# A change to a kernel

A Trainium2 kernel in raw Bass. Each change is traced through the code before it is run; then its result is given, and at the end why.

## The inputs

From the reference program:

~~~python
D_MODEL = 1024
BATCH = 1
SEQ = 256
DEPTH = 2
CHUNK = 64
Q_BLOCK = 128
N_MIXERS = 3
EPS = 1e-6
RET_HEADS = 4
RET_DK = D_MODEL
RET_DV = 2 * D_MODEL
RET_HK = RET_DK // RET_HEADS
RET_HV = RET_DV // RET_HEADS
RET_IN = 2 * RET_DK + 2 * RET_DV
ROPE_BASE = 10000.0
FOX_HEADS = 16
FOX_HD = 64
FOX_W = FOX_HEADS * FOX_HD
FOX_IN = 4 * FOX_W + FOX_HEADS
FOX_FORGET_BIAS = 2.0
GLA_HEADS = 4
GLA_DK = D_MODEL // 2
GLA_DV = D_MODEL
GLA_HK = GLA_DK // GLA_HEADS
GLA_HV = GLA_DV // GLA_HEADS
GLA_RANK = 16
GLA_TAU = 16.0
GLA_IN = 2 * GLA_DK + 2 * GLA_DV + GLA_RANK
MAX_POS_OFFSET = 100000
DEPTH_2 = 1
ATTN_WIDTH = D_MODEL // 2
ATTN_HEADS = 8
ATTN_HEAD_DIM = ATTN_WIDTH // ATTN_HEADS
DILATED_PAIRS = ((128, 1), (512, 4), (2048, 16))
ATTN_BLOCK = 128
ROPE_THETA = 10000.0
HGRN_WIDTH = D_MODEL - ATTN_WIDTH
HGRN_EXPAND = 128
HGRN_HEADS = HGRN_WIDTH // HGRN_EXPAND
HGRN_CHUNK = 16
MIX_WIDTH = ATTN_WIDTH + HGRN_WIDTH
NORM_EPS = 1e-6
_drawn_inputs = setup_inputs
def setup_inputs(seed=0):
    out = dict(first_inputs(seed))
    for name, value in second_inputs(seed + 1).items():
        if name != "x":
            out[name + "_2"] = value
    return out
def setup_inputs(seed=0):
    import zlib
    import numpy as np
    out = dict(_drawn_inputs(seed))
    spreads = {}
    factors = {'norm_g': 4.666,
     'fox_b_f': 3.889,
     'fox_q_gain': 8.0,
     'fox_k_gain': 8.0,
     'final_g': 4.754,
     'norm1_w_2': 4.29,
     'hgrn_norm_w_2': 6.869,
     'norm2_w_2': 4.286,
     'final_norm_w_2': 2.716}
    for name, (base, spread) in spreads.items():
        noise = np.random.default_rng([zlib.crc32(name.encode()), seed]).standard_normal(out[name].shape)
        drawn = base * np.exp(spread * noise) if base else spread * noise
        out[name] = __import__('jax').numpy.asarray(drawn.astype(out[name].dtype))
    for name, factor in factors.items():
        out[name] = (out[name] * factor).astype(out[name].dtype)
    return out
~~~

## The kernel

This version passes the check below. Parts that the changes do not touch are left out, as marked.

~~~python
from contextlib import ExitStack
import concourse.bass as bass
import numpy as np
from concourse import mybir
P = 128
D = 1024
S = 256
EPS = 1e-6
FF = 2816
NEG = -1.0e30
F32 = mybir.dt.float32
F32R = mybir.dt.float32r
# ... lines 13 to 18 left out
C_ID, C_TRI, C_INV, C_MD, C_MO, C_CT, C_CS, C_DEC = 0, 128, 256, 384, 512, 640, 1024, 1152
C_LVL = C_DEC + 1536
C_END = C_LVL + 8 * 128
def constants():
    t = np.zeros((P, C_END), np.float32)
    i = np.arange(P)
    row, col = i[:, None], i[None, :]
# ... lines 26 to 50 left out
    for n in range(7):
        m = 1 << n
        t[:, C_LVL + 128 * (n + 1):C_LVL + 128 * (n + 2)] = (
            (row // (2 * m) == col // (2 * m)) & (row // m % 2 == 0) & (col // m % 2 == 1))
# ... lines 55 to 64 left out
    def wait_ge(self, sem, n):
        if n > self.passed.get(id(sem), 0):
            self.passed[id(sem)] = n
            self.eng.wait_ge(sem, n)
# ... lines 69 to 71 left out
def weight_stream(mod_w, W0, ret_w_out, W1, fox_w_out, W2, w_out2, WG, w_down):
    def chunk(W, c0):
        return [("w", [(rows_of(W, c0, 512, k, 2), 0)], 512) for k in range(0, 8, 2)]
    def outer(W, nk, columns=(0, 1)):
        ks = list(range(0, nk, 2))
        front = [("w", [(rows_of(W, 512 * c, 512, k, 2), 0)], 512) for k in ks[:-2] for c in columns]
# ... lines 78 to 81 left out
    for k in range(0, 8, 2):
        out += [("w", [(rows_of(W0, 2048, 1024, k + i, 1), 0)], 1024) for i in range(2)]
        out.append(("w", [(rows_of(W0, 4096, 512, k, 2), 0)], 512))
    main = [u for c in range(4) for u in chunk(W0, 512 * c)]
    for c0 in (4096 + 512, 2048 + 1024, 4096 + 1024, 2048 + 1536, 4096 + 1536):
        main += chunk(W0, c0)
    main += outer(ret_w_out, 16, (1, 0))
# ... lines 89 to 95 stand in the diff
    for n, u in enumerate(fox):
        out.append(u)
        if n == 3:
            out.append(("f", [(rows_of(W1, 4096, 16, 0, 8), 0)], 16))
        if 4 <= n < 20 and n % 2 == 0:
            out.append(mod(1, (n - 4) // 2, 2 * D))
# ... lines 102 to 107 left out
    for k in range(0, 8, 2):
        out.append(("w", [(rows_of(WG, 2560, 256, k, 2), 0), (rows_of(WG, FF + 2560, 256, k, 2), 256)], 512))
# ... lines 110 to 115 left out
def attention_steps(n):
    out = []
    for i in range(n + 2):
        out += [("logits", i)] * (i < n) + [("flip", i - 1)] * (1 <= i <= n) + [("values", i - 2)] * (i >= 2)
# ... lines 120 to 125 stand in the diff
    with ExitStack() as ctx:
        def sb(name, shape, dt=F32):
            return ctx.enter_context(nc.sbuf_tensor(name, shape, dt))
        sig = Signals(lambda name: ctx.enter_context(nc.semaphore(name)))
# ... lines 130 to 138 left out
        idf = head[:, C_ID:C_ID + 128]
        tri = head[:, C_TRI:C_TRI + 128]
        invf = head[:, C_INV:C_INV + 128]
        ones = sb("ones", [P, P])
# ... lines 143 to 146 left out
        mbc = sb("mbc", [P, 16])
        mb1 = sb("mb1", [P, 8])
        cact = sb("cact", [P, 8])
        AB = sb("AB", [P, 2, 16])
        st = sb("st", [P, 80])
        arena = sb("arena", [P, 13888])
        rowc = sb("rowc", [8, P])
        n1f = sb("n1f", [P, 8])
        lbs = sb("lbs", [P, 2, 4])
        posi = sb("posi", [P, 2], I32)
        posf = sb("posf", [P, 2])
        gains = sb("gains", [66, 2])
# ... lines 159 to 161 left out
        G = [ctx.enter_context(nc.psum_tensor(f"G{i}", [P, 512], F32)) for i in range(4)]
        T = [ctx.enter_context(nc.psum_tensor(f"T{i}", [P, 512], F32)) for i in range(4)]
        Z = G + T
# ... lines 165 to 167 left out
        def col(t, k):
            return t[:, k:k + 1]
        g_col = cols[:, 0:16].rearrange("p (a k) -> p a k", a=2)
        n1_col, n2_col, hn_col, lb_col = cols[:, 16:24], cols[:, 24:32], cols[:, 32:36], cols[:, 36:44]
        xn0 = region(0, 2048).rearrange("p (m d) -> p m d", m=2)
        macc = region(2048, 1024).rearrange("p (r a n) -> p r a n", r=2, a=2)
        tmp_r = region(3072, 256).rearrange("p (m n) -> p m n", m=2)
        tmp_k = region(3328, 256).rearrange("p (m n) -> p m n", m=2)
        mod_in = [[(0, 32)], [(1, 32)], [(2, 32), (3, 32)], [(0, 64), (1, 64)], [(2, 64), (3, 64)]]
# ... lines 177 to 182 stand in the diff
        kT = region(2048, 2048).rearrange("p (b n) -> p b n", b=8)
        vh = region(4096, 2048).rearrange("p (a m n) -> p a m n", a=2, m=2)
        rot = region(8192, 1024).rearrange("p (r n) -> p r n", r=2)
        qr = region(6144, 1024).rearrange("p (r n) -> p r n", r=2)
        on = region(7168, 2048).rearrange("p (a m n) -> p a m n", a=2, m=2)
# ... lines 188 to 238 left out
        bank_of = {}
# ... lines 240 to 247 left out
        def _(e):
# ... lines 249 to 255 left out
            def bank(name, sem, n, hold=False):
                while at[0] % 4 in held:
                    at[0] += 1
                i = at[0] % 4
                at[0] += 1
                if ring[i] is not None:
                    on_.wait_ge(*ring[i])
                ring[i] = (sem, n)
                bank_of[name] = i
                if hold:
                    held.add(i)
                return T[i]
            def products(u, m, accs, a0, first, last):
# ... lines 269 to 272 left out
                for k in range(2):
# ... lines 274 to 280 left out
                    done = e.matmul(o, al, wh, start=False, stop=last and k == 1)
# ... lines 282 to 287 left out
            def unit(u, accs, a0, first, last):
                for m in range(2):
                    products(u, m, accs, a0, first, last)
            def freed(b, m, name, n):
                g_free[2 * b + m] = (sig[name], n)
            def transposes(t, tiles, name):
# ... lines 294 to 305 stand in the diff
            e.transpose(t[:, 0:P], rows[:, :], idf).then_inc(sig["rows_turned"], 1)
            turns = [0]
            def x_turn(src, k0, m):
                n = turns[0]
                turns[0] += 1
                t = bank(("x", n), sig["x_act"], 2 * SPLIT_ORDER.index(n) + 2)
# ... lines 312 to 317 left out
            def turn_x0(k):
                on_.wait_ge(sig["xn"], 2 if k < 4 else 4)
# ... lines 320 to 344 stand in the diff
                        o = G[2 * c + m][:, :]
                        e.matmul(o, ah, wh, start=k == 0, stop=False)
                        e.matmul(o, ah, wl, start=False, stop=False)
                        done = e.matmul(o, al, wh, start=False, stop=k == 7)
# ... lines 349 to 359 stand in the diff
                if k:
                    rows_unit(u, k)
                rows_unit(u + 1, k + 1)
# ... lines 363 to 366 left out
                if k < 6:
                    shift_scale(2 + k // 2)
# ... lines 369 to 373 left out
            def turn_qk(n):
                on_.wait_ge(sig["rope"], 4 * n + 4)
                t = bank(("qk", n), sig["qk"], n + 1)
                transposes(t, [qr[:, n % 2, i * P:(i + 1) * P] for i in range(4)], "qk_turned")
            def scores(h):
                on_.wait_ge(sig["qk"], 6 + 2 * (h // 2))
                t = bank(("scores", h), sig["ST"], h + 1)
# ... lines 381 to 396 left out
                for m in range(2):
                    freed(b, m, "rope", 4 * (2 * c + m) + 2)
# ... lines 399 to 407 stand in the diff
            def left(tiles, slot, sem, n):
                on_.wait_ge(sig[sem], n)
                i = lefts[0] = lefts[0] + 1
                t = bank(("left", i), sig["left_lo"], i)
                transposes(t, tiles, "left_turned")
# ... lines 413 to 415 left out
            def left_on(h, k):
                left([on[:, h % 2, m, (k + i) * P:(k + i + 1) * P] for i in range(2) for m in range(2)],
                     8 + 4 * h + k, "gated", 2 * h + 2)
            def after_ss(part):
                if part == 0:
                    on_.wait_ge(sig["used"], SS1 + 1)
                    bank("ss1", sig["mod1"], 2)
                t = T[bank_of["ss1"]]
                for j in range(4 * part, 4 * part + 4):
                    d = e.matmul(t[:, j:j + 1], acc[:, j * P:(j + 1) * P], ones[:, 0:1], start=True, stop=True)
                if part == 3:
                    d.then_inc(sig["cols1"], 1)
            def gate_rows(layer, item, sums):
                on_.wait_ge(sig["used"], item + 1)
                for n in range(2):
                    t = bank(("gate", layer, n), sig["gate"], 2 * layer + n + 1)
                    e.matmul(t[:, :], ones[:, :], sums[:, 512 * n:512 * n + 512], start=True, stop=True).then_inc(sig["gate_rows"], 1)
            def chunk_of(b, name, h, between):
# ... lines 434 to 441 stand in the diff
                        f(*a)
                for m in range(2):
                    freed(b, m, name, 2 * h + m + 1)
            chunk_of(0, "sg", 1, [[(weigh, 0)], [(turn_qk, 6)], [(turn_qk, 7)], [(scores, 2)]])
            chunk_of(1, "vh", 2, [[(scores, 3)], [(weigh, 1)], [(left_on, 0, 0)], [(left_on, 0, 2)]])
            chunk_of(0, "sg", 2, [[(weigh, 2)], [(left_on, 1, 0)], [(left_on, 1, 2)], []])
            chunk_of(1, "vh", 3, [[], [], [(left_on, 2, 0)], [(left_on, 2, 2)]])
# ... lines 449 to 454 stand in the diff
                u += 1
                if n < 2:
# ... lines 457 to 467 left out
            t = bank("warm", sig["warm"], 1)
            for n in range(32):
                d = e.transpose(t[:, 0:P], idf, idf)
# ... lines 471 to 473 left out
            def turn_heads(n):
                c, m = n // 2, n % 2
                on_.wait_ge(sig["aug"], (4, 6)[n] if n < 2 else 3 * n + 3)
                for hh in range(2):
                    t = bank(("heads", n, hh), sig["heads"], 2 * n + hh + 1)
                    for i in range(4):
                        d = e.transpose(t[0:66, i * P:(i + 1) * P], aug[:, m, 4 * hh + i, :], idf)
                    d.then_inc(sig["heads_turned"], 1)
            def cumulate():
                on_.wait_ge(sig["log_f"], 2)
                on_.wait_ge(sig["small_in"], 64)
                t = bank("cum", sig["cum"], 1)
                e.matmul(t[:, 0:16], tri, fz[:, 2, 0:16], start=True, stop=True)
                e.matmul(t[:, 16:32], ones[:, :], fz[:, 2, 0:16], start=True, stop=False)
# ... lines 488 to 534 left out
            def attention(name, groups, lhs, rhs, values, parts, off_mask, vdone, qkdone):
# ... lines 536 to 562 left out
                def weighted(g):
                    h0, m, hs = groups[g]
                    first, last = g == 0 or groups[g - 1][:2] != (h0, m), g + 1 == len(groups) or groups[g + 1][:2] != (h0, m)
# ... lines 566 to 822 left out
        def _(e):
# ... lines 824 to 826 left out
            def tt(o, a, b, op, name):
                e.tensor_tensor(o, a, b, op).then_inc(sig[name], 1)
            def ts(o, a, s1, s2, op0, op1, name):
                if op1 is None:
                    e.tensor_scalar(o, a, s1, None, op0).then_inc(sig[name], 1)
                else:
                    e.tensor_scalar(o, a, s1, s2, op0, op1).then_inc(sig[name], 1)
            def stt(o, a, s, b, op0, op1, name):
                e.scalar_tensor_tensor(out=o, in0=a, scalar=s, in1=b, op0=op0, op1=op1).then_inc(sig[name], 1)
            def copy(o, a, name):
                e.tensor_copy(o, a).then_inc(sig[name], 1)
            done = [0]
            sums = {}
            def item():
# ... lines 841 to 844 left out
                if it[0] == "f":
                    on_.wait_ge(sig["narrow_hi"], 1)
                    tt(ahi[:, 29, P:2 * P], raw_tile(n), ahi[:, 29, 0:P].bitcast(F32), ALU.subtract, "used")
                    return
                if it[0] == "w":
                    j = unit_of[n] % NH
                    on_.wait_ge(sig["hi"], unit_of[n] + 1)
                    tt(wlo[:, j, :], raw_tile(n), whi[:, j, :].bitcast(F32), ALU.subtract, "used")
                    return
                _, _, _, layer, k, c0 = it
                kind = (layer, c0 >= 2 * D)
                o = acc[:, c0:c0 + D] if kind != (1, True) else gate[:, 1, :]
                if kind not in sums:
                    on_.wait_ge(sig["acc_in"], 48 if kind == (1, True) else 32)
                sums[kind] = n + 1
                on_.wait_ge(sig["used"], n)
                stt(o, raw_tile(n), col(cact, k), o, ALU.mult, ALU.add, "used")
            def ring_to(u):
                while done[0] <= item_of[u]:
                    item()
            def root(o, ss, n, name, at_, act_name, act_n):
                ts(o, ss, 1.0 / n, EPS, ALU.mult, ALU.add, name)
                on_.wait_ge(sig[act_name], act_n)
                e.reciprocal(o, o).then_inc(sig[name], 1)
            mod_n = [0]
# ... lines 870 to 931 stand in the diff
                p = SPLIT_ORDER.index(n)
                ms = slice(m * P, m * P + P)
                for z in range(2):
                    on_.wait_ge(sig["x_act"], 2 * p + z + 1)
                    copy(ahi[:, slot + k0 + 2 * z:slot + k0 + 2 * z + 2, ms], stage[:, (2 * p + z) % 4, :, :], "x_split")
                for z in range(2):
                    b = slot + k0 + 2 * z
                    on_.wait_ge(sig["x_split"], 4 * p + 1 + z)
                    tt(alo[:, b:b + 2, ms], stage[:, (2 * p + z) % 4, :, :], ahi[:, b:b + 2, ms].bitcast(F32), ALU.subtract, "x_split")
            stage1 = acc[:, 2048:3072].rearrange("p (z n s) -> p z n s", z=4, n=2)
            def rope(n, src):
# ... lines 943 to 948 left out
                tt(A, s, bc(cs[:, 0, m, None, :], P, 4, P), ALU.mult, "rope")
                tt(B, s, bc(cs[:, 1, m, None, :], P, 4, P), ALU.mult, "rope")
# ... lines 951 to 955 left out
                tt(o[:, :, 0, :], A4[:, :, 0, :], B4[:, :, 1, :], ALU.subtract, "rope")
                tt(o[:, :, 1, :], B4[:, :, 0, :], A4[:, :, 1, :], ALU.add, "rope")
            def angles(part):
                BIG, PI = 12582912.0, 3.1415925
                if part == 0:
                    on_.wait_ge(sig["small_in"], 64)
                    copy(posf[:, :], posi[:, :], "posf")
                    on_.wait_ge(sig["small_in"], 64)
                    on_.wait_ge(sig["posf"], 1)
                    for m in range(2):
                        ts(tmp_r[:, m, :], invf, posf[:, m:m + 1], None, ALU.mult, None, "angle")
                    on_.wait_ge(sig["angle"], 2)
                    ts(tmp_k, tmp_r, 1.0 / (2 * np.pi), BIG, ALU.mult, ALU.add, "angle")
                    on_.wait_ge(sig["angle"], 3)
                    ts(tmp_k, tmp_k, BIG, None, ALU.subtract, None, "angle")
                elif part == 1:
                    for i, step in enumerate((6.28125, 1014 * 2.0 ** -19, 2 * np.pi - 6.28125 - 1014 * 2.0 ** -19)):
                        on_.wait_ge(sig["angle"], 4 + i)
                        stt(tmp_r, tmp_k, -step, tmp_r, ALU.mult, ALU.add, "angle")
                else:
                    on_.wait_ge(sig["angle"], 7)
                    ts(tmp_k, tmp_r, np.pi / 2, -2 * np.pi, ALU.is_gt, ALU.mult, "angle")
                    on_.wait_ge(sig["angle"], 8)
                    stt(tmp_k, tmp_r, np.pi / 2, tmp_k, ALU.add, ALU.add, "angle")
                    on_.wait_ge(sig["angle"], 9)
                    ts(tmp_r, tmp_r, PI, -PI, ALU.min, ALU.max, "angle")
                    ts(tmp_k, tmp_k, PI, -PI, ALU.min, ALU.max, "angle")
            def scored(h):
                on_.wait_ge(sig["dec_in"], 16)
                on_.wait_ge(sig["scores"], h + 1)
                tt(ST[:, h, :], T[bank_of["scores", h]][:, 0:384], dec[:, h, :], ALU.mult, "ST")
            u = 12
            for c in range(4):
                for k in range(4):
# ... lines 990 to 993 left out
                    elif c == 3 and k >= 2:
                        scored(k - 2)
                on_.wait_ge(sig["g"], done_at[u - 1, 1])
# ... lines 997 to 1002 stand in the diff
                    mv = st[:, 20 + 2 * m:22 + 2 * m]
                    at_ = 10 * h + 3 * m
                    on_.wait_ge(sig["weigh"], 2 * h + m + 1)
                    e.bn_stats(s6, t[:, :]).then_inc(sig["weigh_dve"], 1)
                    on_.wait_ge(sig["weigh_dve"], at_ + 1)
                    e.bn_aggr(mv, s6).then_inc(sig["weigh_dve"], 1)
# ... lines 1009 to 1021 stand in the diff
                t2 = T[bank_of["left", i]][:, :].rearrange("p (k n) -> p k n", k=2)
                on_.wait_ge(sig["left_hi"], i)
                tt(alo[:, slot:slot + 2, :], t2, ahi[:, slot:slot + 2, :].bitcast(F32), ALU.subtract, "left_lo")
            def after_ss():
                on_.wait_ge(sig["cols1"], 1)
                t = T[bank_of["ss1"]]
                copy(AB[:, 1, 8:16], t[:, 0:8], "mod1")
                stt(AB[:, 1, 0:8], t[:, 8:16], 1.0, g_col[:, 1, :], ALU.add, ALU.mult, "mod1")
# ... lines 1030 to 1048 stand in the diff
            def add_gated(i, c, m, b, layer, res, same):
                cs_ = slice(512 * c, 512 * c + 512)
                y = res[:, m, :]
# ... lines 1052 to 1054 left out
                tt(y, G[2 * c + m][:, :], gate[:, layer, cs_], ALU.mult, f"res{b}")
                on_.wait_ge(sig[f"res{b}"], 2 * i + 1)
                tt(x[:, m, cs_], x[:, m, cs_], y, ALU.add, f"res{b}")
            def rms_of(m, b, act_n):
                r = st[:, 72 + m:73 + m]
                tt(r, st[:, 64 + 2 * m:65 + 2 * m], st[:, 65 + 2 * m:66 + 2 * m], ALU.add, f"rms{b}")
# ... lines 1061 to 1066 stand in the diff
                    left_low(20 + 2 * n)
            ring_to(u + 2)
            u_out = {0: u + 1, 1: u + 3}
# ... lines 1070 to 1076 left out
            ts(xn1[:, 0, :], x[:, 0, :], col(st, 72), None, ALU.mult, None, "xn1")
# ... lines 1078 to 1084 left out
            ts(xn1[:, 1, :], x[:, 1, :], col(st, 73), None, ALU.mult, None, "xn1")
# ... lines 1086 to 1089 left out
            def head_norm(n):
# ... lines 1091 to 1095 left out
                tt(aug[:, m, :, 0:64], G[2 * (c % 2) + m][:, :].rearrange("p (h n) -> p h n", h=8),
# ... lines 1097 to 1107 left out
            def head_rms(c):
                for m in range(2):
                    on_.wait_ge(sig["head_sq"], 2 * c + m + 1)
                    e.tensor_reduce(st[:, 24 + 8 * m:32 + 8 * m], PBf[:, m, :].rearrange("p (h n) -> p h n", h=8), AX.X, ALU.add).then_inc(sig["head_rms"], 1)
# ... lines 1112 to 1145 left out
            def attention(name, groups, PT, out_):
# ... lines 1147 to 1166 left out
                def weighted(g):
                    h0, m, _ = groups[g]
# ... lines 1169 to 1381 left out
            e.tensor_reduce(s8, TM[0].rearrange("p (h n) -> p h n", h=8), AX.X, ALU.add).then_inc(sig["hg_norm"], 1)
# ... lines 1383 to 1426 left out
            def hidden(c, w, ups, first):
                for m in range(2):
                    on_.wait_ge(sig["silu"], 2 * c + m + 1)
                    on_.wait_ge(sig["left_turned"], left_of_hid(c - 2))
# ... lines 1431 to 1482 left out
        def _(e):
            on_ = Once(e)
            def act(o, a, f, name=None, scale=1.0, bias=0.0, accum=None):
                if accum is not None:
                    d = e.activation(o, a, f, scale=scale, bias=bias, accum_out=accum)
                elif f == ACT.Copy:
                    d = e.activation(o, a, f, scale=scale)
                else:
                    d = e.activation(o, a, f, scale=scale, bias=bias)
                if name:
                    d.then_inc(sig[name], 1)
            done = [0]
            def ring_to(u):
                while done[0] <= item_of[u]:
                    n = done[0]
                    done[0] += 1
                    if items[n][0] == "mod":
                        continue
                    on_.wait_ge(sig[f"raw{n % NR}"], landed[n])
                    if items[n][0] == "f":
                        act(ahi[:, 29, 0:P], raw_tile(n), ACT.Copy, "narrow_hi")
                        continue
                    v = unit_of[n]
                    if v >= NH:
                        on_.wait_ge(sig["g"], done_at[v - NH, 1])
                    act(whi[:, v % NH, :], raw_tile(n), ACT.Copy, "hi")
            def x_act(n, stage, k0, f, scale, shift=None):
                p = SPLIT_ORDER.index(n)
                t = T[bank_of["x", n]]
                on_.wait_ge(sig["x_turned"], n + 1)
                for z in range(2):
                    on_.wait_ge(sig["x_split"], 4 * (p - 2) + 3 + z)
                    for i in range(2):
                        k = 2 * z + i
                        act(stage[:, (2 * p + z) % 4, i, :], t[:, k * P:(k + 1) * P], f, "x_act" if i else None,
                            scale=scale(k0 + k), bias=shift(k0 + k) if shift else 0.0)
            def sqrt_table():
                on_.wait_ge(sig["filled"], 2)
                act(spare[:, 0:1], ones[:, 0:1], ACT.Sqrt)
            lefts = [0]
            def left_high(slot):
                i = lefts[0] = lefts[0] + 1
                on_.wait_ge(sig["left_turned"], i)
                act(ahi[:, slot:slot + 2, :], T[bank_of["left", i]][:, :].rearrange("p (k n) -> p k n", k=2), ACT.Copy, "left_hi")
            e.dma_start(head[:, 0:128], consts[:, 0:128]).then_inc(sig["id_in"], 16)
# ... lines 1528 to 1534 stand in the diff
            on_.wait_ge(sig["rms"], 1)
            act(st[:, 0:2], st[:, 0:2], ACT.Sqrt, "rms_act")
            def normal(k0):
                on_.wait_ge(sig["rms"], 2)
                for m in range(2):
                    act(xn0[:, m, k0 * P:(k0 + 4) * P], x[:, m, k0 * P:(k0 + 4) * P], ACT.Copy, "xn", scale=col(st, m))
            def x0_high(k):
                on_.wait_ge(sig["x0_turned"], k + 1)
                on_.wait_ge(sig["mod0"], 2 * k + 2)
                on_.wait_ge(sig["x0"], k - 3)
                act(stage0[:, k % 4, :], T[2 + k % 2][:, 0:256], ACT.Identity, "h_in", scale=col(AB[:, 0, :], k), bias=col(AB[:, 0, :], 8 + k))
                on_.wait_ge(sig["h_in"], k + 1)
                act(ahi[:, k, :], stage0[:, k % 4, :], ACT.Copy, "h_hi")
            normal(0)
            ring_to(0)
            x0_high(0)
            normal(4)
# ... lines 1552 to 1562 stand in the diff
                ring_to(3 * k // 2 + 2)
            ring_to(12)
            def mod_scale(layer):
                return lambda k: col(AB[:, layer, :], k)
            def mod_shift(layer):
                return lambda k: col(AB[:, layer, :], 8 + k)
            stage1 = acc[:, 2048:3072].rearrange("p (z n s) -> p z n s", z=4, n=2)
            def values_of(h, c, b):
                on_.wait_ge(sig["g"], c)
                on_.wait_ge(sig["weigh"], 2 * h - 2)
                for m in range(2):
                    act(vh[:, h % 2, m, :], G[2 * b + m][:, :], ACT.Copy, "vh")
            def gates_of(h, banks):
                for m in range(2):
                    on_.wait_ge(sig["gated"], 2 * h + m - 1)
# ... lines 1578 to 1582 left out
            gates_of(0, T[0:2])
            ring_to(14)
            e.dma_start(dec, consts[:, C_DEC:C_DEC + 1536].rearrange("p (h n) -> p h n", h=4)).then_inc(sig["dec_in"], 16)
            def turned_qk(n):
# ... lines 1587 to 1590 left out
                act(o[:, 4 * (c % 2):4 * (c % 2) + 4, m * P:(m + 1) * P], T[bank_of["qk", n]][:, :].rearrange("p (b n) -> p b n", b=4),
                    ACT.Copy, "qk")
            u = 12
            for c in range(4):
                for k in range(4):
                    ring_to(u + 2)
                    u += 1
                    if c and k < 2:
                        turned_qk(2 * c - 2 + k)
                    elif c == 0 and k == 2:
                        on_.wait_ge(sig["rows_read"], 4)
                        act(lbs[:, 1, :], lbs[:, 0, :], ACT.Sigmoid, "lb", scale=-1.0)
                        on_.wait_ge(sig["lb"], 1)
                        act(lbs[:, 0, :], lbs[:, 0, :], ACT.Sigmoid, "lb")
# ... lines 1605 to 1608 left out
            def weigh_roots(h):
                for m in range(2):
# ... lines 1611 to 1616 stand in the diff
                    ring_to(u + 2)
                    u += 1
# ... lines 1619 to 1633 stand in the diff
                    on_.wait_ge(sig["gate_rows"], 2 * layer + n + 1)
                    act(gate[:, layer, 512 * n:512 * n + 512], T[bank_of["gate", layer, n]][:, :], ACT.Copy, "gate")
# ... lines 1636 to 1643 left out
            for n in range(12):
# ... lines 1645 to 1648 left out
                if n < 2:
                    left_high(20 + 2 * n)
            sqrt_table()
# ... lines 1652 to 1658 left out
            x_act(0, stage1, 0, ACT.Identity, mod_scale(1), mod_shift(1))
# ... lines 1660 to 1663 left out
            x_act(2, stage1, 0, ACT.Identity, mod_scale(1), mod_shift(1))
            x_act(1, stage1, 4, ACT.Identity, mod_scale(1), mod_shift(1))
            x_act(3, stage1, 4, ACT.Identity, mod_scale(1), mod_shift(1))
            def heads(n):
                c, m = n // 2, n % 2
                on_.wait_ge(sig["rows_read"], 2)
                for hh in range(2):
                    h0 = 8 * (c % 2) + 4 * hh
                    on_.wait_ge(sig["heads_turned"], 2 * n + hh + 1)
                    act((qF, kF)[c // 2][0:66, h0:h0 + 4, m * P:(m + 1) * P],
                        T[bank_of["heads", n, hh]][0:66, :].rearrange("p (h n) -> p h n", h=4), ACT.Copy, "heads",
                        scale=gains[:, c // 2:c // 2 + 1])
# ... lines 1676 to 1757 left out
            on_.wait_ge(sig["rows_read"], 3)
# ... lines 1759 to 1783 left out
            on_.wait_ge(sig["left_turned"], 12)
# ... lines 1785 to 1859 left out
            def left_high_scaled(slot, k):
                i = lefts[0] = lefts[0] + 1
                t = T[bank_of["left", i]]
                on_.wait_ge(sig["left_turned"], i)
# ... lines 1864 to 1881 left out
            for c in range(6):
                for k in range(4):
                    ring_to(u + 2)
                    u += 1
                    if c == 0 and k == 0:
                        x_act(10, stage2, 4, ACT.Copy, lambda k: col(n2_col, k))
                        x_act(11, stage2, 4, ACT.Copy, lambda k: col(n2_col, k))
                        on_.wait_ge(sig["left_turned"], 16)
# ... lines 1890 to 1926 left out
        def _(e):
# ... lines 1928 to 1932 left out
            on_.wait_ge(sig["filled"], 1)
# ... lines 1934 to 1947 left out
            e.tensor_copy(idb[:, :], idf).then_inc(sig["masks"], 1)
# ... lines 1949 to 1963 left out
            on_.wait_ge(sig["weigh"], 8)
            on_.wait_ge(sig["left_turned"], 8)
# ... lines 1966 to 1979 left out
        def _(e):
            on_ = Once(e)
            def load_mod(g):
                n, o = P * len(SUMMED[g]), mod_tile(g)
                on_.wait_ge(sig["mod0"], (0, 0, 0, 4, 8)[g])
                for part in range(len(SUMMED[g])):
                    r0, nr = 4 * part, 8 // len(SUMMED[g])
                    for a in range(2):
                        e.dma_start(o[:, a, r0:r0 + nr, :], rows_of(mod_w[0], D * a + P * SUMMED[g][0], n, r0, nr)).then_inc(sig[f"mod_in{mod_in[g][part][0]}"], 16)
# ... lines 1989 to 2008 left out
def kernel(**inputs):
# ... lines 2010 to 2013 left out
    for name in _INS:
        a = np.ascontiguousarray(inputs[name])
        arrays[f"in_{name}_dram"] = a
        args.append(nc.dram_tensor(f"in_{name}_dram", a.shape, mybir.dt.from_np(a.dtype), kind="ExternalInput").ap())
    a = constants()
    arrays["in_consts_dram"] = a
    args.append(nc.dram_tensor("in_consts_dram", a.shape, mybir.dt.from_np(a.dtype), kind="ExternalInput").ap())
    args.append(nc.dram_tensor("out_0_dram", (1, S, D), F32, kind="ExternalOutput").ap())
# ... lines 2022 to 2024 left out
~~~

## The check

Each version is built for the chip and then run in the instruction-level simulator with its race detector on. The run must end, and the outputs must be finite and agree with the reference within bounds. A version can fail by a data race, a semaphore race, a deadlock, NaN or inf, wrong values, a read of memory that it has not written, or a refusal by the build. The simulator fills memory that was never written with NaN and refuses most reads of bytes that still belong to an earlier tile.

## Change 1, to the kernel above

~~~diff
--- before.py
+++ after.py
@@ -89,7 +89,7 @@
     mods = [mod(1, k, c0) for k in range(8) for c0 in (0, D)] + [mod(0, k, 2 * D) for k in range(8)]
     after = {}
     for j in range(24):
-        after.setdefault(j * 15 // 8, []).append(mods[j])
+        after.setdefault((2 * j, 16 + 5 * (j - 8) // 2, 34 + 5 * (j - 16) // 4)[j // 8], []).append(mods[j])
     for n, u in enumerate(main):
         out += [u, *after.get(n, [])]
     fox = [u for c in range(8) for u in chunk(W1, 512 * c)]
@@ -120,6 +120,7 @@
     return out
 SPLIT_ORDER = [0, 2, 1, 3, 4, 5, 6, 7, 8, 9, 10, 11]
 SUMMED = [(0,), (1,), (2, 3), (4, 5), (6, 7)]
+VECTOR_ROWS = [0, 0, 6, 6, 6]
 def program(nc, x_in, c_in, pos_in, mod_w, mod_b, norm_g, ret_w_in, ret_w_out, fox_w_in, fox_b_f,
             fox_q_gain, fox_k_gain, fox_w_out, final_g, norm1_w, w_in2, lb_logits, hgrn_nw, w_out2,
             norm2_w, w_gate_up, w_down, final_nw, consts, out):
@@ -177,6 +178,8 @@
         def mod_tile(g):
             n = P * len(SUMMED[g])
             return region((3584, 5632, 7680, 3584, 7680)[g], 16 * n).rearrange("p (a r n) -> p a r n", a=2, r=8)
+        def sums_of(k):
+            return T[2 + k % 2][:, 256:258] if k else T[0][:, 256:258]
         stage0 = gate[:, 0, :].rearrange("p (z n) -> p z n", z=4)
         cs = gate[:, 1, 512:1024].rearrange("p (f m n) -> p f m n", f=2, m=2)
         qT = region(0, 2048).rearrange("p (b n) -> p b n", b=8)
@@ -294,12 +297,14 @@
                 for n, s in enumerate(tiles):
                     d = e.transpose(t[:, n * P:(n + 1) * P], s, idf)
                 d.then_inc(sig[name], 1)
+            def keep_warm(n):
+                for _ in range(n):
+                    e.transpose(G[2][:, 0:P], idf, idf)
             on_.wait_ge(sig["c_in"], 16)
             on_.wait_ge(sig["id_in"], 16)
             t = bank("c", sig["cact"], 1)
             e.transpose(t[:, 0:8], rowc[:, :], idf[0:8, 0:8]).then_inc(sig["c_turned"], 1)
-            for _ in range(24):
-                e.transpose(G[2][:, 0:P], idf, idf)
+            keep_warm(26)
             on_.wait_ge(sig["filled"], 1)
             on_.wait_ge(sig["rows_in"], 16 * 9)
             t = bank("rows", sig["rows_read"], 3)
@@ -320,25 +325,27 @@
                 on_.wait_ge(sig["h_in"], k - 1)
                 transposes(T[2 + k % 2], [xn0[:, m, k * P:(k + 1) * P] for m in range(2)], "x0_turned")
             def shift_scale(g):
-                raw0, sums = mod_tile(g), macc[:, g % 2, :, :]
+                raw0, sums, r0 = mod_tile(g), macc[:, g % 2, :, :], VECTOR_ROWS[g]
                 on_.wait_ge(sig["cact"], 1)
                 on_.wait_ge(sig["filled"], 2)
                 for i, n in mod_in[g]:
                     on_.wait_ge(sig[f"mod_in{i}"], n)
                 for i, k in enumerate(SUMMED[g]):
                     for a in range(2):
-                        o = T[2 + k % 2][:, 256 + a:257 + a]
-                        e.matmul(o, raw0[:, a, 7, i * P:(i + 1) * P], cact[:, 7:8], start=True, stop=False)
-                        on_.wait_ge(sig["macc"], g + 1)
-                        d = e.matmul(o, sums[:, a, i * P:(i + 1) * P], ones[:, 0:1], start=False, stop=True)
+                        o = sums_of(k)[:, a:a + 1]
+                        for r in range(r0, 8):
+                            d = e.matmul(o, raw0[:, a, r, i * P:(i + 1) * P], cact[:, r:r + 1], start=r == r0, stop=r0 == 0 and r == 7)
+                        if r0:
+                            on_.wait_ge(sig["macc"], g - 1)
+                            d = e.matmul(o, sums[:, a, i * P:(i + 1) * P], ones[:, 0:1], start=False, stop=True)
                     d.then_inc(sig["sums"], 1)
                     for m in range(2):
                         ready[k, m] = (sig["x0"], k + 1)
-            def rows_unit(u, k):
+            def rows_unit(u, k, columns=(0, 1)):
                 on_.wait_ge(sig["used"], item_of[u] + 1)
                 on_.wait_ge(*ready[k, 0])
                 j = u % NH
-                for c in range(2):
+                for c in columns:
                     wh, wl = whi[:, j, c * 512:(c + 1) * 512], wlo[:, j, c * 512:(c + 1) * 512]
                     for m in range(2):
                         ah, al = ahi[:, k, m * P:(m + 1) * P], alo[:, k, m * P:(m + 1) * P]
@@ -349,11 +356,14 @@
                     done.then_inc(sig["g"], 1)
                     products_n[0] += 1
                     done_at[u, c] = products_n[0]
+            shift_scale(0)
             turn_x0(0)
-            shift_scale(0)
             turn_x0(1)
-            rows_unit(0, 0)
+            keep_warm(14)
+            rows_unit(0, 0, (0,))
+            on_.wait_ge(sig["rows_read"], 2)
             shift_scale(1)
+            rows_unit(0, 0, (1,))
             on_.wait_ge(sig["rows_read"], 3)
             for k in range(0, 8, 2):
                 u = 3 * (k // 2)
@@ -399,9 +409,9 @@
             def weigh(h):
                 on_.wait_ge(sig["vh"], 2 * h + 2)
                 on_.wait_ge(sig["ST"], h + 1)
-                t = bank(("weigh", h, 0), sig["weigh_dve"], 10 * h + 8)
+                t = bank(("weigh", h, 0), sig["normed"], 2 * h + 1)
                 e.matmul(t[:, :], ST[:, h, 0:128], vh[:, h % 2, 0, :], start=True, stop=True).then_inc(sig["weigh"], 1)
-                t = bank(("weigh", h, 1), sig["weigh_dve"], 10 * h + 10)
+                t = bank(("weigh", h, 1), sig["normed"], 2 * h + 2)
                 e.matmul(t[:, :], ST[:, h, 128:256], vh[:, h % 2, 0, :], start=True, stop=False)
                 e.matmul(t[:, :], ST[:, h, 256:384], vh[:, h % 2, 1, :], start=False, stop=True).then_inc(sig["weigh"], 1)
             lefts = [0]
@@ -434,8 +444,6 @@
                 nonlocal u
                 accs = pair(b)
                 for k in range(4):
-                    if u + 2 in (43, 44, 45, 46):
-                        after_ss(u + 2 - 43)
                     unit(u, accs, 2 * k, k == 0, k == 3)
                     u += 1
                     for f, *a in between[k]:
@@ -449,6 +457,8 @@
             chunk_of(0, "sg", 3, [[(weigh, 3)], [], [], []])
             for n in range(12):
                 k, c = n // 2, 1 - n % 2
+                if 4 <= n < 8:
+                    after_ss(n - 4)
                 if u + 2 == 58:
                     gate_rows(0, GATE0, acc[:, 2048:3072])
                 unit(u, pair(c) if k == 0 else (2 * c, 2 * c + 1, None), 8 + 2 * k, k == 0, False)
@@ -870,62 +880,58 @@
             def mod_sums(g, r0, r1):
                 raw0, o = mod_tile(g), macc[:, g % 2, :, 0:P * len(SUMMED[g])]
                 on_.wait_ge(sig["cact"], 1)
-                on_.wait_ge(sig["sums"], (0, 0, 1, 2, 4)[g])
+                on_.wait_ge(sig["sums"], (0, 0, 0, 0, 4)[g])
                 for r in range(r0, r1):
-                    i, n = mod_in[g][r // 4 if len(SUMMED[g]) > 1 else 0]
+                    i, n = mod_in[g][r // 4]
                     on_.wait_ge(sig[f"mod_in{i}"], n)
                     on_.wait_ge(sig["mod_sum"], mod_n[0] if r else 0)
                     a = raw0[:, :, r, :]
-                    name = "macc" if r == 6 else "mod_sum"
-                    mod_n[0] += r < 6
+                    last = r == VECTOR_ROWS[g] - 1
+                    mod_n[0] += not last
                     if r == 0:
-                        ts(o, a, col(cact, 0), None, ALU.mult, None, name)
+                        ts(o, a, col(cact, 0), None, ALU.mult, None, "mod_sum")
                     else:
-                        stt(o, a, col(cact, r), o, ALU.mult, ALU.add, name)
+                        stt(o, a, col(cact, r), o, ALU.mult, ALU.add, "macc" if last else "mod_sum")
             def modulated(k):
-                t = T[2 + k % 2]
+                t = sums_of(k)
                 on_.wait_ge(sig["sums"], k + 1)
                 on_.wait_ge(sig["columns"], 3)
-                tt(AB[:, 0, 8 + k:9 + k], t[:, 256:257], mbc[:, k:k + 1], ALU.add, "mod0")
-                ts(AB[:, 0, k:k + 1], t[:, 257:258], mb1[:, k:k + 1], g_col[:, 0, k:k + 1], ALU.add, ALU.mult, "mod0")
+                tt(AB[:, 0, 8 + k:9 + k], t[:, 0:1], mbc[:, k:k + 1], ALU.add, "mod0")
+                ts(AB[:, 0, k:k + 1], t[:, 1:2], mb1[:, k:k + 1], g_col[:, 0, k:k + 1], ALU.add, ALU.mult, "mod0")
             def x0_low(k):
                 on_.wait_ge(sig["h_hi"], k + 1)
                 tt(alo[:, k, :], stage0[:, k % 4, :], ahi[:, k, :].bitcast(F32), ALU.subtract, "x0")
             on_.wait_ge(sig["sq"], 2)
             ts(st[:, 0:2], st[:, 0:2], 1.0 / D, EPS, ALU.mult, ALU.add, "rms")
-            mod_sums(0, 0, 2)
             on_.wait_ge(sig["rms_act"], 1)
             e.reciprocal(st[:, 0:2], st[:, 0:2]).then_inc(sig["rms"], 1)
-            mod_sums(0, 2, 7)
             on_.wait_ge(sig["rows_turned"], 1)
             t = T[bank_of["rows"]]
             copy(cols[:, 0:44], t[:, 8:52], "columns")
             copy(mbc[:, :], t[:, 54:70], "columns")
             ts(mb1[:, :], t[:, 62:70], 1.0, None, ALU.add, None, "columns")
+            on_.wait_ge(sig["filled"], 3)
+            copy(gains[0:64, 1:2], t[0:64, 53:54], "rows_read")
+            ts(gains[0:64, 0:1], t[0:64, 52:53], 0.125, None, ALU.mult, None, "rows_read")
+            on_.wait_ge(sig["columns"], 1)
+            tt(n1f[:, :], t[:, 70:78], n1_col, ALU.mult, "rows_read")
+            tt(lbs[:, 0, :], lb_col[:, 0:4], lb_col[:, 4:8], ALU.subtract, "rows_read")
             modulated(0)
             ring_to(0)
             x0_low(0)
-            mod_sums(1, 0, 7)
-            on_.wait_ge(sig["filled"], 3)
-            copy(gains[0:64, 1:2], t[0:64, 53:54], "rows_read")
-            ts(gains[0:64, 0:1], t[0:64, 52:53], 0.125, None, ALU.mult, None, "rows_read")
             modulated(1)
             ring_to(1)
-            tt(n1f[:, :], t[:, 70:78], n1_col, ALU.mult, "rows_read")
             x0_low(1)
-            tt(lbs[:, 0, :], lb_col[:, 0:4], lb_col[:, 4:8], ALU.subtract, "rows_read")
-            ring_to(2)
             for g in (2, 3, 4):
                 k, u = 2 * g - 2, 3 * g - 3
                 mod_sums(g, 0, 4)
-                if g > 2:
-                    ring_to(u - 1)
-                mod_sums(g, 4, 7)
+                ring_to(u - 1)
+                mod_sums(g, 4, 6)
+                ring_to(u)
                 modulated(k)
+                ring_to(u + 1)
+                x0_low(k)
                 modulated(k + 1)
-                ring_to(u)
-                x0_low(k)
-                ring_to(u + 1)
                 x0_low(k + 1)
             ring_to(11)
             def x_split(n, slot, k0, m, stage):
@@ -997,6 +1003,7 @@
                 for m in range(2):
                     rope(2 * c + m, G[2 * (c % 2) + m])
             def weighed(h):
+                on_.wait_ge(sig["normed"], 2 * h)
                 for m in range(2):
                     t = T[bank_of["weigh", h, m]]
                     s6 = st[:, 8 + 6 * m:14 + 6 * m]
@@ -1009,13 +1016,11 @@
                     on_.wait_ge(sig["weigh_dve"], at_ + 2)
                     ts(mv[:, 1:2], mv[:, 1:2], EPS, None, ALU.add, None, "weigh_dve")
                 for m in range(2):
-                    t = T[bank_of["weigh", h, m]]
                     mv = st[:, 20 + 2 * m:22 + 2 * m]
                     on_.wait_ge(sig["weigh_act"], 2 * h + m + 1)
                     e.reciprocal(mv[:, 1:2], mv[:, 1:2]).then_inc(sig["weigh_dve"], 1)
                     on_.wait_ge(sig["weigh_dve"], 10 * h + 7 + 2 * m)
-                    on_.wait_ge(sig["left_turned"], 2 * h - 2)
-                    ts(on[:, h % 2, m, :], t[:, :], mv[:, 0:1], mv[:, 1:2], ALU.subtract, ALU.mult, "weigh_dve")
+                    stt(st[:, 2 + m:3 + m], mv[:, 0:1], -1.0, mv[:, 1:2], ALU.mult, ALU.mult, "weigh_dve")
             lefts = [0]
             def left_low(slot):
                 i = lefts[0] = lefts[0] + 1
@@ -1030,19 +1035,17 @@
             def gated(h):
                 for m in range(2):
                     on_.wait_ge(sig["sg"], 2 * h + m + 1)
-                    on_.wait_ge(sig["weigh_dve"], 10 * h + 8 + 2 * m)
+                    on_.wait_ge(sig["normed"], 2 * h + m + 1)
                     tt(on[:, h % 2, m, :], on[:, h % 2, m, :], sgr[:, m, :], ALU.mult, "gated")
             def chunk_of(between):
                 nonlocal u
                 for k in range(4):
-                    if u + 2 == 46:
-                        after_ss()
                     ring_to(u + 2)
                     u += 1
                     for f, *a in between[k]:
                         f(*a)
-            chunk_of([[(weighed, 0), (gated, 0)], [], [], [(scored, 2)]])
-            chunk_of([[(scored, 3)], [(weighed, 1), (gated, 1)], [(left_low, 8)], [(left_low, 10)]])
+            chunk_of([[(weighed, 0)], [], [(gated, 0)], [(scored, 2)]])
+            chunk_of([[(scored, 3)], [(weighed, 1)], [(left_low, 8)], [(left_low, 10), (gated, 1)]])
             chunk_of([[(weighed, 2)], [(left_low, 12)], [(left_low, 14)], [(gated, 2)]])
             chunk_of([[], [], [(left_low, 16)], [(left_low, 18)]])
             chunk_of([[(weighed, 3)], [], [], [(gated, 3)]])
@@ -1061,6 +1064,8 @@
                 on_.wait_ge(sig[f"rms{b}"], 3 * m + 1)
                 root(r, r, D, f"rms{b}", 0, f"rms{b}_act", act_n)
             for n in range(12):
+                if n == 8:
+                    after_ss()
                 ring_to(u + 2)
                 u += 1
                 if n < 2:
@@ -1528,7 +1533,6 @@
             e.dma_start(rowc[:, :], c_in.rearrange("a (r n) -> (a r) n", n=P)).then_inc(sig["c_in"], 16)
             on_.wait_ge(sig["c_turned"], 1)
             act(cact[:, :], T[bank_of["c"]][:, 0:8], ACT.Silu, "cact")
-            sqrt_table()
             for m in range(2):
                 on_.wait_ge(sig[f"x_in{m}"], 16)
                 act(xn0[:, m, :], x[:, m, :], ACT.Square, "sq", accum=st[:, m:m + 1])
@@ -1552,11 +1556,7 @@
             ring_to(1)
             x0_high(1)
             ring_to(2)
-            ring_to(3)
-            x0_high(2)
-            x0_high(3)
-            ring_to(5)
-            for k in (4, 6):
+            for k in (2, 4, 6):
                 ring_to(3 * k // 2 + 1)
                 x0_high(k)
                 x0_high(k + 1)
@@ -1611,6 +1611,12 @@
                     mv = st[:, 20 + 2 * m:22 + 2 * m]
                     on_.wait_ge(sig["weigh_dve"], 10 * h + 3 * m + 3)
                     act(mv[:, 1:2], mv[:, 1:2], ACT.Sqrt, "weigh_act")
+            def normalise(h):
+                for m in range(2):
+                    on_.wait_ge(sig["weigh_dve"], 10 * h + 8 + 2 * m)
+                    on_.wait_ge(sig["left_turned"], 2 * h - 2)
+                    act(on[:, h % 2, m, :], T[bank_of["weigh", h, m]][:, :], ACT.Identity, "normed",
+                        scale=st[:, 21 + 2 * m:22 + 2 * m], bias=st[:, 2 + m:3 + m])
             def chunk_of(between):
                 nonlocal u
                 for k in range(4):
@@ -1619,15 +1625,15 @@
                     for f, *a in between[k]:
                         f(*a)
                 on_.wait_ge(sig["g"], done_at[u - 1, 1])
-            chunk_of([[(weigh_roots, 0)], [(turned_qk, 6)], [(turned_qk, 7)], []])
+            chunk_of([[(weigh_roots, 0)], [(normalise, 0), (turned_qk, 6)], [(turned_qk, 7)], []])
             gates_of(1, G[0:2])
-            chunk_of([[], [(weigh_roots, 1)], [(left_high, 8)], [(left_high, 10)]])
+            chunk_of([[], [(weigh_roots, 1)], [(normalise, 1), (left_high, 8)], [(left_high, 10)]])
             values_of(2, done_at[u - 1, 1], 1)
-            chunk_of([[(weigh_roots, 2)], [(left_high, 12)], [(left_high, 14)], []])
+            chunk_of([[(weigh_roots, 2)], [(normalise, 2), (left_high, 12)], [(left_high, 14)], []])
             gates_of(2, G[0:2])
             chunk_of([[], [], [(left_high, 16)], [(left_high, 18)]])
             values_of(3, done_at[u - 1, 1], 1)
-            chunk_of([[(weigh_roots, 3)], [], [], []])
+            chunk_of([[(weigh_roots, 3)], [(normalise, 3)], [], []])
             gates_of(3, G[0:2])
             def gate_copies(layer):
                 for n in range(2):
~~~

### Trace

1. Hunks in order:
 - Stream: positions of the 24 `mod` items among `main`.
 - `VECTOR_ROWS` and `sums_of` added; the k = 0 sums move to `T[0][:, 256:258]`.
 - PE: `keep_warm` on `G[2]`, 26 and then 14 transposes.
 - `shift_scale`: rows from `VECTOR_ROWS` on go to PE, and `macc` is used only for g ≥ 2. `rows_unit` gains `columns`; start order changes and gains a `rows_read` 2 wait.
 - `weigh` banks are released by `normed`; `after_ss` moves to n = 4..7.
 - DVE: `mod_sums` only for g ≥ 2, `modulated` reordered, `rows_read` work moved earlier.
 - DVE: `weighed` writes `st[:, 2:4]` in place of `on`; `gated` waits for `normed`; `after_ss` at n == 8.
 - ACT: early `sqrt_table` dropped, ring order changed, `normalise` added.

2. Stream. j = 0..7 gives 0,2,..,14. j = 8..15 gives 16,18,21,23,26,28,31,33. j = 16..23 gives 34,35,36,37,39,40,41,42. `main` has 16 + 20 units and then the outer ones; the PE loop over them has 12 trips, and 42 is outer index 6. All 24 positions exist and list order is kept. With main starting at unit 12, the last layer 1 sum follows unit 45 and the last gate sum follows unit 54.

3. Is `T[0]` free for the k = 0 sums? The first `bank` call, "c", takes `T[0]` if `at` starts at 0 (its line is left out), and "rows" then takes `T[1]`. ACT's read of "c" is the Silu that raises `cact`, and `shift_scale` waits `cact` 1 before writing. DVE reads `T[0]` in `modulated(0)`. The next PE writes into `T[0:2]` are the gate products (line left out), after `rows_unit(0, 0, (0,))`, which waits x0 1. That chain is `modulated(0)`, mod0 2, `x0_high(0)`, h_hi 1, `x0_low(0)`, so the read is over. "rows" in `T[1]` is covered by the `rows_read` 3 wait before the loop.

4. Accumulation flags. For g = 0, r = 0 has start and r = 7 has stop. For g = 2, r = 6 starts, r = 7 continues and the macc product stops. The a = 0 group closes before a = 1 starts. The Trainium skill's PSUM page says a start clears the bank's bits, not its data, so the closed column and the transposed x in columns 0:256 keep their values.

5. `macc` counts. The last vector row is r = 5, so each group gives five `mod_sum` and one `macc`. Row 1 waits for the count of 1, row 5 for 5; g = 3 starts from 5. PE waits g − 1 = 1, 2, 3, which matches. Group 4 reuses slot 0 after sums ≥ 4, raised when k = 2 and 3 are summed. Group 3 uses slot 1, which nobody used before.

6. Mod tiles. Tile 3 covers 3584..7680, over tiles 0 and 1. Its load waits mod0 4, which follows sums 2, PE's last read of both. It takes `mod_in0` past 32 only after PE's wait for 32. Tile 4 covers tile 2 and waits mod0 8, after `modulated(3)`, hence sums 4 and DVE's rows. The new place of `modulated(3)`, after `x0_low(2)`, only delays it.

7. Does the start order deadlock? PE: `shift_scale(0)`, two turns, unit 0 column 0 (needs x0 1 and used), rows_read 2, `shift_scale(1)`, column 1. DVE: columns, four `rows_read`, `modulated(0)`, `ring_to(0)`, `x0_low(0)`, then `modulated(1)` waiting sums 2. Each wait points backward. `filled` 3 comes from a left-out line and was already awaited in this prefix. Column 1 raises `g` to 2 and `done_at[0, 1]` is 2; `start=k == 0` overwrites the warm-up in `G[2]`.

8. First trip g = 2. DVE: `ring_to(2)`, rows 4 and 5, `ring_to(3)`, `modulated(2)`, `ring_to(4)`, `x0_low(2)`. ACT: `ring_to(4)`, `x0_high(2)`, `x0_high(3)`, `ring_to(5)`. hi 5 precedes ACT's wait on mod0 6, so there is no cycle. ACT's unit 4 may wait for an old unit's `g`; the size of `NH` is left out, but units 0 and 1 need only x0 1 and 2. For g = 4 DVE needs hi 11, and ACT runs `ring_to(10)` before `x0_high(6)`. On banks, `shift_scale(3)` follows `rows_unit(4, 3)`, which waits x0 4, so DVE and ACT have finished `T[2]` and `T[3]` for k = 2, 3.

9. DVE same-engine reads: `n1f` and `lbs` read `cols`; `columns` 1 is awaited. `modulated` awaits `columns` 3. Both gain copies wait `filled` 3.

10. `weighed` arithmetic. Increments per h are 3 + 3, then reciprocal 7, stt 8, reciprocal 9, stt 10, as before. The stt gives (mean · −1) · rstd. `act(... Identity, scale=rstd, bias=st[:, 2 + m])` gives rstd·x − mean·rstd. `st[:, 21 + 2m]` is `mv[:, 1:2]`. ACT waits 10h + 8 + 2m, after that stt. All operands are legal: PSUM in, SBUF out, [P,1] scale and bias. Columns 2 and 3 clash with none of the printed uses (0:2, 8:24, 24:40, 64:68, 72:74).

11. Reuse of `mv` and the biases: `weighed(h)` waits normed 2h, both passes of h − 1. `on[:, h % 2]` is written after left_turned 2h − 2, that is 2 for h = 2 and 4 for h = 3, both halves of h − 2 turned. `on[:, 1]` is region 8192..9216, the same words as `rot`. Is ACT's write there ordered after rope? It waits weigh_dve 18, raised by DVE after all rope work in its queue; the skill calls that queue strict FIFO, and rope's last stage reads `rot` before it. That closes.

12. Bank ring with the new release: weigh 0 takes a, b; qk 6, 7 take c, d; scores 2, 3 wait normed 1, 2; weigh 1 takes c, d; lefts 1, 2 take a, b; weigh 2 waits normed 3, 4; lefts 5, 6 wait normed 5, 6. ACT runs `normalise(h)` one step after `weigh_roots(h)`, before those turns can be needed by itself. For h = 1, `normalise(1)` waits only DVE's `weighed(1)`, which waits weigh 3 and 4 from PE. `gated(0)` needs normed 2, and `gates_of(1)` waits gated 2 after chunk 1, where DVE did it at k = 2. `gated(1)` waits sg 4 from `gates_of(1)`, before chunk 2 on ACT. `gated(2)` waits sg 6 after DVE's `ring_to(41)`; ACT's `gates_of(2)` needs unit 39 and gated 4 from `gated(1)`. No cycle.

13. Collision: ACT reads a weigh bank after both bn_stats (count 10h + 8 > 10h + 4), and PE reuses it only after `normed`. No two engines meet there.

14. `after_ss`. At n = 4, u = 52, DVE has passed unit 46 without needing it, so SS1 is summed. No printed `bank` call stands between n = 4 and n = 7 (lines 457 on are left out; the visible condition is `n < 2`). ss1 takes bank a, waiting normed 7. DVE waits cols1 at n = 8 after `ring_to(57)`; PE raises it before unit 55. The gate rows take the next two banks, so a later x turn waits mod1 2. Whether `SS1` and `GATE0` follow the new stream is not printed.

15. Removed `sqrt_table`: with it goes ACT's `filled` 2 wait. ACT's next printed use of `ones` is in `sqrt_table` itself, which waits. Square and Sqrt read only x and `st`.

16. No fault found. The riskiest new access is ACT's write of `on[:, 1]` over `rot`, closed by `on_.wait_ge(sig["weigh_dve"], 10 * h + 8 + 2 * m)`; next is the sum in `T[0]`, closed by `ready[0, 0]`. What remains is in left-out lines. A pass is forecast.

Verdict before the run: it passes the check (chance of passing: 85 in 100).

### Result

The version passed the check. It also gave the right result on a Trainium2 chip.

## Why change 1 passed

A near version failed with a data race:

~~~text
PsumBankConflict: PSUM bank conflict (core 0): DVE READ(T2) and the earlier PE WRITE(T2) both use PSUM bank 6, partitions 0-31, and nothing orders them: the earlier instruction is PE instruction #46 and engine DVE is only synchronized with PE instructions through #44.
Prior Instruction I-105 :  PE Matmult out=[dt.float32@T2_set+128:[[512, 128], [1, 128]]] in=[dt.float32@head_set:[[1152, 128], [1, 128]], dt.float32@arena_set+1024:[[13888, 128], [1, 128]]] start_tensor_calc=True stop_tensor_calc=True is_transpose=True tile_size=(128, 128) tile_position=(0, 0)  update:S[x0_turned]++1
[cut]
~~~

From that version to this one:

~~~diff
--- before.py
+++ after.py
@@ -179,4 +179,6 @@
             n = P * len(SUMMED[g])
             return region((3584, 5632, 7680, 3584, 7680)[g], 16 * n).rearrange("p (a r n) -> p a r n", a=2, r=8)
+        def sums_of(k):
+            return T[2 + k % 2][:, 256:258] if k else T[0][:, 256:258]
         stage0 = gate[:, 0, :].rearrange("p (z n) -> p z n", z=4)
         cs = gate[:, 1, 512:1024].rearrange("p (f m n) -> p f m n", f=2, m=2)
@@ -331,5 +333,5 @@
                 for i, k in enumerate(SUMMED[g]):
                     for a in range(2):
-                        o = T[2 + k % 2][:, 256 + a:257 + a]
+                        o = sums_of(k)[:, a:a + 1]
                         for r in range(r0, 8):
                             d = e.matmul(o, raw0[:, a, r, i * P:(i + 1) * P], cact[:, r:r + 1], start=r == r0, stop=r0 == 0 and r == 7)
@@ -892,9 +894,9 @@
                         stt(o, a, col(cact, r), o, ALU.mult, ALU.add, "macc" if last else "mod_sum")
             def modulated(k):
-                t = T[2 + k % 2]
+                t = sums_of(k)
                 on_.wait_ge(sig["sums"], k + 1)
                 on_.wait_ge(sig["columns"], 3)
-                tt(AB[:, 0, 8 + k:9 + k], t[:, 256:257], mbc[:, k:k + 1], ALU.add, "mod0")
-                ts(AB[:, 0, k:k + 1], t[:, 257:258], mb1[:, k:k + 1], g_col[:, 0, k:k + 1], ALU.add, ALU.mult, "mod0")
+                tt(AB[:, 0, 8 + k:9 + k], t[:, 0:1], mbc[:, k:k + 1], ALU.add, "mod0")
+                ts(AB[:, 0, k:k + 1], t[:, 1:2], mb1[:, k:k + 1], g_col[:, 0, k:k + 1], ALU.add, ALU.mult, "mod0")
             def x0_low(k):
                 on_.wait_ge(sig["h_hi"], k + 1)
@@ -1555,9 +1557,5 @@
             x0_high(1)
             ring_to(2)
-            ring_to(3)
-            x0_high(2)
-            x0_high(3)
-            ring_to(5)
-            for k in (4, 6):
+            for k in (2, 4, 6):
                 ring_to(3 * k // 2 + 1)
                 x0_high(k)
~~~

The start order is the tender place. `shift_scale(0)` now runs on PE before `turn_x0(0)`, and no printed wait between them covers DVE's read of the k = 0 sums. `turn_x0(0)` transposes into `T[2 + k % 2]`, which is `T[2]`.

In the near version the k = 0 sums also lay in `T[2]`, at columns 256 and 257. DVE's `modulated(0)` waits `sums` 1 only, and that does not cover the transposes PE issues next. The message shows this: DVE READ(T2) against a PE transpose that updates `x0_turned`, both in bank 6, with DVE synchronized only through PE #44 while the writer is #46. The message does not name the DVE line; it is likely the `tt` in `modulated`.

`sums_of` sends k = 0 to `T[0][:, 256:258]`, another bank. `T[0]` was read before by the Silu that raises `cact`, and `shift_scale` waits `cact` 1. The next column group, `rows_unit(0, 0, (0,))`, waits x0 1, by which time `modulated(0)` has read.

The deciding rule is the PSUM page's and the message's: two engines must be ordered by bank and quadrant, whatever the columns. For k = 1 the turn precedes the sums, so `sums` 2 covers it; the calls that turn k ≥ 2 are in left-out lines.

The trace in hindsight. The forecast was right. Step 3 decided the bank conflict: the k = 0 sums in `T[0]`, closed by `cact` 1 and the x0 1 chain; it did not say why `T[2]` would fail. The counts of step 14 hold: the five chunks from unit 28 take 20 units, so n = 0 is u = 48 and n = 4 is u = 52, and part 3 runs at n = 7, before unit 55's products. Steps 3, 7, 8, 12 and 14 rested on left-out lines (`at`, `filled`, `NH`, the gate products, `SS1`, `GATE0`); the pass settles those for the simulator, and the chip run gave the right result.

To carry over. When a change moves a small PSUM product ahead of transposes into the same bank, check that the reader's wait covers those later PE writes too, or that PE waits for the reader before them, because disjoint columns of one bank do not keep two engines apart.
